# A change to a kernel

A Trainium2 kernel in raw Bass. Each change is traced through the code before it is run; then its result is given, and at the end why.

## The inputs

From the reference program:

~~~python
D_MODEL = 1024
BATCH = 1
SEQ = 256
DEPTH = 2
N_MIXERS = 3
NORM_EPS = 1e-6
ROPE_THETA = 500000.0
NEG_INF = -1e30
POS_OFFSET_MAX = 4096
DILATED_PAIRS = ((128, 1), (512, 4), (2048, 16))
A_GROUPS = len(DILATED_PAIRS)
A_HEAD_DIM = 128
A_HEADS = D_MODEL // A_HEAD_DIM
ROT_DIM = A_HEAD_DIM // 4
B_HEAD_DIM = 64
B_HEADS = D_MODEL // B_HEAD_DIM
B_DECAY_LORA = 64
B_ICLR_LORA = 64
B_GATE_LORA = 128
B_N_MU = 8
B_DECAY_SCALE = math.exp(-0.5)
B_GN_EPS = 64e-5
C_HEADS = D_MODEL // 64
C_Q_LORA = 384
C_KV_LORA = 128
C_NOPE = 64
C_ROPE = ROT_DIM
C_V = 64
Q_BLOCK = 128
D_FF = 2816
N_EXPERTS = 8
TOP_K = 2
D_FF_EXPERT = 3584
kernel_name = "hybrid_dilated_rwkv7_mla_moe_encoder"
~~~

The reference program's inputs, by name, type and shape:

~~~text
x: float32 [1, 256, 1024]
positions: int32 [1, 256]
ln_mix: float32 [2, 1024]
ln_ffn: float32 [2, 1024]
a_wqkv: float32 [1, 1024, 9216]
a_qk_norm: float32 [1, 2, 3, 128]
a_wo: float32 [1, 1024, 1024]
b_mu: float32 [1, 8, 1024]
b_wrkv: float32 [1, 3, 1024, 1024]
b_w0: float32 [1, 2, 1024]
b_w1: float32 [1, 2, 1024, 64]
b_w2: float32 [1, 2, 64, 1024]
b_a0: float32 [1, 2, 1024]
b_a1: float32 [1, 2, 1024, 64]
b_a2: float32 [1, 2, 64, 1024]
b_g1: float32 [1, 1024, 128]
b_g2: float32 [1, 128, 1024]
b_kk: float32 [1, 1024]
b_ka: float32 [1, 1024]
b_rk: float32 [1, 1024]
b_lnx: float32 [1, 2, 1024]
b_wo: float32 [1, 1024, 1024]
c_wa: float32 [0, 1024, 544]
c_qa_norm: float32 [0, 384]
c_kva_norm: float32 [0, 128]
c_wq_b: float32 [0, 384, 1536]
c_wkv_b: float32 [0, 128, 2048]
c_qk_norm: float32 [0, 2, 96]
c_wo: float32 [0, 1024, 1024]
f_w13: float32 [1, 1024, 5632]
f_w2: float32 [1, 2816, 1024]
m_router: float32 [1, 1024, 8]
m_w13: float32 [1, 8, 1024, 7168]
m_w2: float32 [1, 8, 3584, 1024]
~~~

## The kernel

This version passes the check below. Parts that the changes do not touch are left out, as marked.

~~~python
import collections
import math
from contextlib import ExitStack
import numpy as np
import concourse.bass as bass
from concourse import mybir
F32 = mybir.dt.float32
I32 = mybir.dt.int32
ALU = mybir.AluOpType
ACT = mybir.ActivationFunctionType
AX = mybir.AxisListType.X
P = 128
D = 1024
S = 256
T = S // P
KB = D // P
# ... lines 17 to 24 left out
EXPERTS = 8
RH = 64
RQ = 256
NQ = D // RQ
RHD = D // RH
COLS = (slice(0, RH), slice(RH, P))
QUADS = tuple(slice(32 * a, 32 * a + 32) for a in range(4))
# ... lines 32 to 50 left out
U_BWO = 2
U_DENSE = U_QKV + U_AWO + U_FF + U_RKV + U_BWO
U_EXPERT = 21
GE = FFE // 256
CAP = 96
OVER = 6
LIGHT = 64
RANK_AT = (0, 4, 1, 5, 2, 6, 3, 7)
IS_LIGHT = tuple(r >= 4 for r in RANK_AT)
ROOM = tuple(LIGHT if a else CAP for a in IS_LIGHT)
RUNS_AT = tuple((2 if a else 3) * (GE // 2) for a in IS_LIGHT)
RUNS0 = tuple(sum(RUNS_AT[:n]) for n in range(EXPERTS + 1))
RESULTS0 = tuple(2 + sum(1 if a and e < EXPERTS - 1 else 2 for e, a in enumerate(IS_LIGHT[:n])) for n in range(EXPERTS + 1))
assert IS_LIGHT[-1]
FULL = EXPERTS
C_ID = 0
C_FREQ = C_ID + P
C_TIE = C_FREQ + 16
C_HALF = C_TIE + 64
C_ROW = C_HALF + 2
# ... lines 71 to 77 stand in the diff
def constants():
    c = np.zeros((P, C_ALL), np.float32)
    mask = np.zeros((P, T * 512), np.float32)
    c[:, C_ID:C_ID + P] = np.eye(P)
    where = np.arange(S)
    token = (where % 16) * 16 + where // 64 + 4 * ((where // 16) % 4)
    for t in range(T):
        own = token[t * P:(t + 1) * P]
        near = np.abs(own[:, None] - token[None, :]) <= 64
        four = (own[:, None] - own[None, :]) % 4 == 0
        sixteen = (own[:, None] - own[None, :]) % 16 == 0
        mask[:, t * 512:(t + 1) * 512] = np.where(np.concatenate([near, four, sixteen], 1), 0.0, NEG)
    c[:, C_FREQ:C_FREQ + 16] = (np.float32(500000.0) ** (-np.arange(0, ROT, 2, dtype=np.float32) / np.float32(ROT)))[None]
    i = np.arange(P)
    r, q = i[:, None], i[None, :]
    same = r // BLK == q // BLK
    for n, m in enumerate([(r < q) & same, (r < q) & ~same, (r > q) & same, (r > q) & ~same, r <= q, r < q, r >= q, r > q]):
        c[:, C_TRI + n * P:C_TRI + (n + 1) * P] = m
    e = np.arange(8)
    c[:, C_TIE:C_TIE + 64] = (e[None, :] < e[:, None]).reshape(1, 64)
    c[:, C_HALF] = i < P // 2
    c[:, C_HALF + 1] = i >= P // 2
    c[:, C_ROW:C_ROW + P] = i[None, :]
    first, last = (i < P // 2)[:, None].astype(np.float32), (i >= P // 2)[:, None].astype(np.float32)
    for n, m in enumerate([(r <= q) - first, (r < q) - first, (r >= q) - last, (r > q) - last]):
        c[:, C_CEN + n * P:C_CEN + (n + 1) * P] = m
# ... lines 104 to 109 stand in the diff
        self.eng, self.sem, self.n = eng, sem, 0
    def link(self, ins):
        self.n += 1
        ins.then_inc(self.sem, 1)
        self.eng.wait_ge(self.sem, self.n)
def expert_plan(first):
    order, u = [], first
    for g in range(GE):
        order.append(("up", g, u)); u += 1
        if g >= 3 and g % 2:
            order.append(("down", (g - 3) // 2, u)); u += 1
    order.append(("down", GE // 2 - 1, u))
    return order
def build(nc, x_in, xp_in, pos_in, const_in, mask_in, vec_in, rows_in, qk_rows, qk_cols, wqkv, awo, wrkv, w0, w1, w2, a0, a1, a2,
          g1, g2, bwo, fw13, fw2, router, mw13, mw2, out):
    ctx = ExitStack()
    with ctx:
        arena = ctx.enter_context(nc.sbuf_tensor("arena", [P, WORDS], F32))
        ps = ctx.enter_context(nc.psum_tensor("ps", [P, 8, 512], F32))
        def sem(name):
            return ctx.enter_context(nc.semaphore(name))
# ... lines 131 to 133 left out
            def take(self, *shape, parts=P):
                n = math.prod(shape)
                v = arena[0:parts, self.at:self.at + n]
                self.at += n
                assert self.at <= self.end, (self.at, self.end)
                if len(shape) > 1:
                    names = "abcd"[:len(shape)]
                    v = v.rearrange(f"p ({' '.join(names)}) -> p {' '.join(names)}",
                                    **{n: s for n, s in zip(names, shape)})
                return v
        fixed = Region(0, WORDS)
        ring = [fixed.take(SLOT) for _ in range(R)]
        x = fixed.take(T, D)
        vec = fixed.take(96)
# ... lines 148 to 152 left out
        const = fixed.take(C_ALL)
        union = fixed.at
        masks_at = union - C_ALL + C_TRI
        ident = const[:, C_ID:C_ID + P]
        def tri(n):
            return const[:, C_TRI + n * P:C_TRI + (n + 1) * P]
        m = Region(union, WORDS)
        hT = m.take(KB, S)
# ... lines 161 to 163 left out
        attn = m.take(T, D)
# ... lines 165 to 167 left out
        sq = m.take(2, 512)
        rope_tmp = m.take(3, 4, ROT)
        probs = m.take(3, 512)
        pT = m.take(2, 4, P)
        cs = m.take(2, T, ROT)
        ang = m.take(4, T, 16)
        amask = m.take(T, 512)
        m = Region(RQ_SLOTS * SLOT, R * SLOT)
        w_sums = [[m.take(4, 256) for _ in range(3)] for _ in range(2)]
        tok_sums = [m.take(4, P) for _ in range(4)]
        m = Region(union, WORDS)
        assert m.take(KB, S).offset == hT.offset
        hidF = [m.take(16, S)]
        m = Region(m.at, m.at + 2560)
        hid = m.take(T, 256)
        sg = m.take(T, 256)
        up_0, up_1, gate_1, ff_first, ff_mid, ff_late = (m.take(256) for _ in range(6))
        m = Region(union, union + KB * S)
        hid_sums = [[m.take(2, P) for _ in range(4)] for _ in range(2)]
        m = Region(union + KB * S, union + KB * S + 16 * S)
# ... lines 188 to 194 stand in the diff
        place = m.take(T, EXPERTS + 1)
        place2 = m.take(T, 2 * EXPERTS)
        cmp_a = m.take(T, EXPERTS, EXPERTS)
        cmp_b = m.take(T, EXPERTS, EXPERTS)
        ones = m.take(P)
# ... lines 200 to 206 stand in the diff
        over_f = m.take(2 * OVER + 1)
        over_i = m.take(2 * OVER + 1).bitcast(I32)
        pick = m.take(2, T, P)
# ... lines 210 to 215 stand in the diff
        assert m.at <= WORDS - 3 * SLOT
        m = Region(WORDS - 3 * SLOT, WORDS)
        dense_slot, late_slot, tenth = (m.take(SLOT) for _ in range(3))
        LATE_AT = m.at - 2 * SLOT
        m = Region(masks_at, WORDS)
        masks_slot, moT_slot = (m.take(SLOT) for _ in range(2))
        ring += [late_slot, masks_slot, dense_slot, tenth, moT_slot]
        m = Region(union, WORDS)
        rkv = m.take(3, T, D)
        loraT = [m.take(S, parts=LORA + 1) for _ in range(4)]
        sgT = m.take(S)
        after_pre = m.at
        hP = m.take(KB, S + 2)
        hR = hP[:, :, 1:S + 1]
        after_pads = after_pre + 2 * KB
        d_f = m.take(KB, S)
        d_b = m.take(KB, S)
        d_c = m.take(KB, S)
        mx = m.take(2, KB, S)
        xn2 = mx[:, 0].rearrange("p k s -> p (k s)").rearrange("p (t d) -> p t d", t=T)
# ... lines 236 to 327 left out
            return (slice(0, P - edge), slice(edge, P))[side]
        def lanes_of(i):
            d, t = SETS[i]
            return (d * 2 + t) * 4
        def ar_of(q, i):
            return ar_late[q % 2][i // 2] if i % 2 else ar_early[i // 2]
        def mo_of(q, i):
            return mo_late[q % 2][i // 2] if i % 2 else mo_early[i // 2]
        slot_full = [sem(f"slot_full{i}") for i in range(R + 5)]
        in_x = [sem("in_x0"), sem("in_x1")]
        in_const, in_vec, in_small, in_mask, out_done = sem("in_ident"), sem("in_vec"), sem("in_small"), sem("in_mask"), sem("out_done")
        dve_step, pool_step = sem("dve_step"), sem("pool_step")
        rms_ss, rms_ms, rms_rt, rms_xn, rms_tp, rms_h = (sem("rms_" + n) for n in ("ss", "ms", "rt", "xn", "tp", "h"))
        half_ss, in_half = sem("half_ss"), sem("in_half")
        tables, qkgain = sem("tables"), sem("qkgain")
        proj_ready, proj_taken = sem("proj_ready"), sem("proj_taken")
        sums_ok, copied, combined = sem("operand_sums_ok"), sem("copied"), sem("combined")
        sq_ready, ms_ready, rt_ready, turned_in, rope_ready = (sem(n) for n in ("sq_ready", "ms_ready", "rt_ready", "ff_rows_turned_in", "rope_ready"))
        qkT_ps, qkT_sb = sem("qkT_ps"), sem("qkT_sb")
        sc_ps, masked, maxed, prob_rdy, pT_ps, pT_sb, o_ps, o_sb = (sem(n) for n in ("sc_ps", "masked", "maxed", "prob_rdy", "pT_ps", "pT_sb", "o_ps", "o_sb"))
# ... lines 348 to 353 stand in the diff
        pick_ok, pickT_ps, pickT_sb, picked_ps, picked_sb = (sem(n) for n in ("pick_ok", "pickT_ps", "pickT_sb", "picked_ps", "picked_sb"))
        up_ps, sge_sb, hide_sb, hidT_sb, down_ps, y_sb, back_ps, back_sb, last_half = (
            sem(n) for n in ("up_ps", "sge_sb", "hide_sb", "hidT_sb", "down_ps", "result_sb", "back_ps", "back_sb", "last_half"))
        in_lora, mix_ready, mix_ps, mix_sb, pad_ok = (sem(n) for n in ("in_lora", "mix_ready", "mix_ps", "mix_sb", "pad_ok"))
        rkv_ps, rkv_sb = sem("rkv_ps"), sem("rkv_sb")
        head_done = sem("head_done")
        gate_ps, gn_last, db_ready = (sem(n) for n in ("gate_ps", "gn_ms_then_rt", "db_ready"))
        in_par = sem("in_par")
        in_rowA = [sem("in_rowA0"), sem("in_rowA1")]
        in_rowB = [sem("in_rowB0"), sem("in_rowB1")]
        class Pair:
            def __init__(self, name):
                self.ps, self.sb = sem(name + "_ps"), sem(name + "_sb")
        def chain(q, late, d):
            return q * 4 + late * 2 + d + 1
        PAIR_AT = (0, 2, 1, 3)
        def at_pair(q, i):
            return q * 4 + PAIR_AT[i] + 1
        def at_set(q, i):
            return q * 4 + i + 1
# ... lines 374 to 382 left out
        in_router, router_ok = sem("in_router"), sem("router_gain_ok")
# ... lines 384 to 443 left out
        H_DONE = (16, 32, 48, 64)
# ... lines 445 to 462 left out
        def tokens_of(t, i):
            return hT[:, 4 * i:4 * i + 4, t * P:(t + 1) * P]
        def down_quarter(j, i, n):
            h = down_blocks(j)
            return unit(DN0 + j)[:, 0:2 * h * D].rearrange("p (k n) -> p k n", n=D)[:, h * i:h * i + h, 512 * n:512 * n + 512]
# ... lines 468 to 492 left out
        def _(sp):
# ... lines 494 to 500 left out
            def ff_unit(kind, u, w13, wd, ff, rows=512):
# ... lines 502 to 504 left out
                else:
                    n = rows // P
                    s = unit(u)[:, 0:n * D].rearrange("p (k n) -> p k n", n=D)
# ... lines 508 to 521 left out
            for u in range(U_QKV):
# ... lines 523 to 525 left out
                if u == 6:
                    sp.dma_start(const[:, C_TIE:C_ALL], const_in[:, C_TIE:C_ALL]).then_inc(in_mask, 16)
                    sp.dma_start(amask.rearrange("p t n -> p (t n)"), mask_in).then_inc(in_mask, 16)
                hg, g, kind = u // 9, u % 9 // 3, u % 3
                col = (kind * GROUPS + g) * D + hg * 512
# ... lines 531 to 549 left out
            def lora_params(q):
                c = q * RQ
                for j, (wj, w_bias) in enumerate(((w2[0], w0[0]), (w2[1], w0[1]), (a2[0], a0[0]), (a2[1], a0[1]))):
                    sp.dma_start(par_l[0:LORA, j], wj[:, c:c + RQ]).then_inc(in_par, 16)
                    sp.dma_start(par_l[LORA:LORA + 1, j], w_bias[c:c + RQ].unsqueeze(0)).then_inc(in_par, 16)
            sp.wait_ge(x_done, 4)
# ... lines 556 to 630 left out
            def first_free(u):
# ... lines 632 to 642 left out
                elif slot == 7:
                    sp.wait_ge(lg_ps, T)
# ... lines 645 to 679 left out
        def _(pe):
            mm = pe.matmul
            def run(o, pairs, **kw):
                for n, (a, b) in enumerate(pairs):
                    last = mm(o, a, b, start=(n == 0), stop=(n == len(pairs) - 1))
                return last
            def by_halves(o, pairs):
                for n, (a, b) in enumerate(pairs):
                    for c in COLS:
                        last = mm(o[c], a[:, c], b, start=(n == 0), stop=(n == len(pairs) - 1))
                return last
            def keep_warm(bank, times):
                for _ in range(times):
                    mm(ps[:, bank, 0:S], ident, const[:, 0:S], start=True, stop=True)
            def rms_transposes(n, src, t, banks):
# ... lines 695 to 698 left out
                for b in range(4):
                    if (n, t) == (2, 1):
                        pe.wait_ge(rms_h, H_DONE[1] + 2 * b + 2)
# ... lines 702 to 705 left out
            def x_transposes(t, ready):
                pe.wait_ge(*ready)
                for b in range(4):
                    for f in range(2):
                        c = (2 * b + f) * P
                        last = pe.transpose(ps[:, b, f * S + t * P:f * S + (t + 1) * P], x[:, t, c:c + P], ident)
                    last.then_inc(x_turned, 1)
# ... lines 713 to 718 left out
            def out_products(t, n, ks):
                w = unit(U_QKV + n).rearrange("p (k n) -> p k n", n=512)
                for k in ks:
                    last = mm(ps[:, OUT_BANK[2 * n + t], :], oT[:, k, t * P:(t + 1) * P], w[:, k, :], start=(k == 0), stop=(k == KB - 1))
                return last
            def two_rows_of_blocks(bank, a, b, start, stop):
                n = a.shape[1]
                for k in range(n):
                    last = mm(ps[:, bank, 0:b.shape[2]], a[:, k, :], b[:, k, :], start=(start and k == 0), stop=(stop and k == n - 1), skip_group_check=True)
# ... lines 728 to 736 left out
            def ff_first_unit(between):
                arrived(pe, FF0)
                w = unit(FF0).rearrange("p (k n) -> p k n", n=512)
                for t in range(T):
                    for k in range(KB):
                        pe.wait_ge(rms_h, H_DONE[0] + t * KB + max(k + 1, 2))
                        last = mm(ps[:, 2 * t, :], hT[:, k, t * P:(t + 1) * P], w[:, k, :], start=(k == 0), stop=(k == KB - 1))
# ... lines 744 to 821 left out
            for hg in range(HG):
# ... lines 823 to 832 left out
                def quarter_product(bank, a, b, start, stop):
                    for k in range(4):
                        last = mm(ps[:, bank, 0:256], a[:, k, :], b[:, k, :], start=(start and k == 0), stop=(stop and k == 3), skip_group_check=True)
                    return last
                def first_unit():
                    w = unit(0).rearrange("p (k n) -> p k n", n=512)
                    for half in range(2):
# ... lines 840 to 843 left out
                        for t in range(T):
                            for k in range(4 * half, 4 * half + 4):
                                pe.wait_ge(rms_h, KB * t + max(k + 1, 2))
                                last = mm(ps[:, 2 * t, :], hT[:, k, t * P:(t + 1) * P], w[:, k, :], start=(k == 0), stop=(k == KB - 1))
# ... lines 848 to 967 left out
            keep_warm(6, 7)
            rms_transposes(2, xn2, 1, (0, 1, 2, 3))
            keep_warm(6, 3)
            for n in range(2):
                arrived(pe, RKV0 + n)
            for k in range(KB):
                pe.wait_ge(mix_ready, k + 1)
                for n in range(2):
                    w = unit(RKV0 + n).rearrange("p (k n) -> p k n", n=512)
                    for t in range(T):
                        last = mm(ps[:, 4 + 2 * n + t, :], MIXES[0][2][:, k, t * P:(t + 1) * P], w[:, k, :], start=(k == 0), stop=(k == KB - 1))
# ... lines 979 to 981 left out
            for bank in range(2):
                pe.wait_ge(mix_ready, (2 * bank + 3) * KB)
                for k in range(KB):
                    for a, r in enumerate(COLS):
                        j = 2 * bank + a
                        last = mm(ps[r, bank, 0:S], lw1[:, (0, 2, 1, 3)[j], k, :], MIXES[j + 1][2][:, k, :], start=(k == 0), stop=(k == KB - 1))
# ... lines 988 to 1013 left out
            def cumulated(q, d):
                pe.wait_ge(za.sb, q * 4 + 2 * d + 2)
                cen = [const[:, C_CEN + (2 * d + n) * P:C_CEN + (2 * d + n + 1) * P] for n in range(2)]
# ... lines 1017 to 1020 left out
            def ends(q, d):
# ... lines 1022 to 1024 left out
                for pr in range(2):
                    last = run(ps[:, 2 * d, RQ + pr:RQ + pr + 1], [(sig[:, 1 - d, pr * P:(pr + 1) * P], const[:, C_HALF + d:C_HALF + d + 1])])
# ... lines 1027 to 1070 left out
            def add_y(t, h, lhsT, rhs, first=False, last=False):
                at = t * RQ + h * RH
                for c in COLS:
                    ins = mm(ps[c, 4, at:at + RH], lhsT[:, c], rhs, start=first, stop=last, skip_group_check=True)
# ... lines 1075 to 1111 left out
            def head_turn(q):
# ... lines 1113 to 1122 left out
                if not nq:
                    keep_warm(0, 7)
# ... lines 1125 to 1283 left out
                    for t in range(T):
                        c = (2 * b + f) * P
                        last = pe.transpose(ps[:, b, f * S + t * P:f * S + (t + 1) * P], mixo[:, t, c:c + P], ident)
                last.then_inc(oT_ps, 1)
            w = [unit(BWO0 + n).rearrange("p (k n) -> p k n", n=512) for n in range(2)]
            for n in range(2):
                arrived(pe, BWO0 + n)
            def out_part(n, ks):
                for t in range(T):
                    for k in ks:
                        mm(ps[:, 4 + 2 * n + t, :], moT[:, k, t * P:(t + 1) * P], w[n][:, k, :], start=(k == 0), stop=False)
            pe.wait_ge(head_done, NQ)
            mix_transposes(0)
            for b in (1, 2):
                mix_transposes(b)
                pe.wait_ge(oT_sb, 5 + b - 1)
                for n in range(2):
                    out_part(n, (2 * b - 2, 2 * b - 1))
            pe.wait_ge(oT_sb, 7)
            out_part(0, (4, 5))
            pe.wait_ge(head_done, NQ + 1)
# ... lines 1305 to 1318 stand in the diff
                        x_transposes(0, (x_done, 6))
# ... lines 1320 to 1328 stand in the diff
            run(ps[:, 5, 0:EXPERTS], [(tri(US), chosen[:, 0, :])])
            run(ps[:, 5, EXPERTS:2 * EXPERTS], [(tri(US), chosen[:, 1, :]), (ones, chosen[:, 0, :])]).then_inc(place_ps, 1)
            run(ps[:, 6, 0:EXPERTS], [(ones, chosen[:, 0, :]), (ones, chosen[:, 1, :])]).then_inc(place_ps, 1)
            def pick_transposes(c, b, chosen):
                pe.wait_ge(pick_ok, chosen * 2)
                for t in range(T):
                    last = pe.transpose(ps[:, 4, t * P:(t + 1) * P], pick[:, b, t, :], ident)
                last.then_inc(pickT_ps, 1)
            def gather_half(b, half, width, back=None):
                if half and back is not None:
                    pe.wait_ge(pickT_sb, back)
                for k in range(4):
                    f = (4 * half + k) * P
                    last = run(ps[:, (7, 4)[half], k * P:k * P + width], [(xn[:, t, f:f + P], pick[:, b, t, 0:width]) for t in range(T)])
                last.then_inc(picked_ps, 1)
            def scatter(results, b, back, width):
                pe.wait_ge(y_sb, results)
                pe.wait_ge(pickT_sb, back)
                for k in range(4):
                    t, h = k // 2, k % 2
                    run(ps[:, (4, 7, 0, 1)[k], :], [(pickT[0:width, b, t, :], yb[0:width, h * 512:(h + 1) * 512])]).then_inc(back_ps, 1)
            def expert(n, runs, results, light, c, b, plan, landed, between=None):
                per = 2 if light else 3
                def down_halves(g, w, first, end, rest=None):
                    for k in range(4):
                        if k == 2 and rest is not None:
                            rest()
                        for a, r in enumerate(COLS):
                            last = mm(ps[r, 5, :], hidT[:, g % 2, k, 0:64], w[:, k, a * 512:(a + 1) * 512],
                                      start=(first and k == 0), stop=(end and k == 3), skip_group_check=True)
                    return last
                def down_quarters(g, w, first, end):
                    for k in range(4):
                        for a, r in enumerate(QUADS):
                            last = mm(ps[r, 6, 0:256], hidT[:, g % 2, k, 64:CAP], w[:, k, a * 256:(a + 1) * 256],
                                      start=(first and k == 0), stop=(end and k == 3), skip_group_check=True)
                    return last
                pair = []
                for kind, g, u in plan:
# ... lines 1368 to 1372 left out
                    if kind == "up":
# ... lines 1374 to 1377 left out
                        for k in range(KB):
                            if g == 0 and k % 4 == 0:
                                pe.wait_ge(picked_sb, c * 2 + (k // 4 - 1))
                            for a, r in enumerate(COLS):
                                last = mm(ps[r, g % 4, 0:256], picked[:, b, k, 0:64], w[:, k, a * 256:(a + 1) * 256], start=(k == 0), stop=(k == KB - 1))
                        last.then_inc(up_ps, 1)
                        pair.append(w)
                        if g % 2 and not light:
# ... lines 1386 to 1389 left out
                            for k in range(KB):
                                for a, r in enumerate(QUADS):
                                    last = mm(ps[r, (7, 4)[p % 2], 0:256], picked[:, b, k, 64:CAP], pair[a % 2][:, k, a // 2 * 256:a // 2 * 256 + 256],
# ... lines 1393 to 1398 left out
                    else:
                        w = unit(u).rearrange("p (k n) -> p k n", n=D)
# ... lines 1401 to 1412 left out
            keep_warm(7, 1)
# ... lines 1414 to 1475 left out
        def _(act):
            act.dma_start(const[:, 0:C_TIE], const_in[:, 0:C_TIE]).then_inc(in_const, 16)
            act.dma_start(vec, vec_in).then_inc(in_vec, 16)
# ... lines 1479 to 1495 left out
            def heads_in(b):
                act.wait_ge(oT_ps, b + 1)
                for f in range(2):
                    last = act.activation(oT[:, 2 * b + f, :].rearrange("p (l q r) -> p r q l", q=4, r=4),
                                          ps[:, TURN_BANK[b], f * S:(f + 1) * S].rearrange("p (r q l) -> p r q l", r=4, q=4), ACT.Copy)
# ... lines 1501 to 1505 left out
            for hg in range(HG):
                def move(n, t):
                    kind, g = n % 3, n % 9 // 3
                    if kind < 2 and n >= hg * 9:
                        c = qk_tile(n, t)
                        act.wait_ge(qkT_ps, c + 1)
                        act.activation((qT, kT)[kind][:, g, :, t * P:(t + 1) * P],
                                       ps[:, 2 + c % 2, :].rearrange("p (h n) -> p h n", h=4), ACT.Copy,
# ... lines 1514 to 1525 left out
                def copy_first(n):
# ... lines 1527 to 1529 left out
                    act.activation(first_sum, ps[:, n % 2, 0:256], ACT.Copy, scale=x_scale(0)).then_inc(copied, 1)
                def copy_mid(n):
                    act.wait_ge(proj_ready, product(n, "S2"))
                    act.activation(mid_sum, ps[:, n % 2, 0:256], ACT.Copy, scale=x_scale(1)).then_inc(copied, 1)
                def copy_late(n):
                    act.wait_ge(proj_ready, product(n, "S1"))
                    act.activation(late_sum, ps[:, n % 2, 0:256], ACT.Copy, scale=x_scale(1)).then_inc(copied, 1)
                def copy_out(n):
                    act.wait_ge(proj_ready, product(n, "S4"))
                    act.activation(tile_half(n, 0, 1), ps[:, n % 2, 0:256], ACT.Copy, scale=x_scale(0)).then_inc(copied, 1)
# ... lines 1540 to 1543 left out
                for n in range(hg * 10, hg * 9 + 9):
                    if n == 0:
                        for t in range(T):
                            act.wait_ge(proj_ready, t + 1)
                            act.wait_ge(rms_rt, t + 1)
                            act.activation(qn[:, 0, t].rearrange("p h d -> p (h d)"), ps[:, 2 * t, :], ACT.Copy, scale=x_scale(t)).then_inc(copied, 1)
# ... lines 1550 to 1578 left out
                for j in range(8):
# ... lines 1580 to 1583 left out
                    act.activation(pT[:, c % 2].rearrange("p a b -> p (a b)"), ps[:, 2, :], ACT.Copy).then_inc(pT_sb, 1)
# ... lines 1585 to 1595 left out
            rms_squares(1, probs[:, 0:2].rearrange("p a b -> p (a b)"), (x_done, 2, 4))
            def ff_copied(dst, bank, count):
                act.wait_ge(proj_ready, count)
                act.activation(dst, ps[:, bank, 0:256], ACT.Copy).then_inc(copied, 1)
# ... lines 1600 to 1603 left out
            def ff_turned_in(i):
                act.wait_ge(turned_ps, i + 1)
                act.activation(hid_rows(i).rearrange("p f s -> p (f s)"), ps[:, 2 + i % 2, :], ACT.Copy).then_inc(turned_in, 1)
# ... lines 1607 to 1626 left out
            act.activation(down_first, ps[:, DOWN_BANK["P1"], :], ACT.Copy).then_inc(copied, 1)
            def mix_gain(t):
                for k in range(KB):
                    if k % 2 == 0:
                        act.wait_ge(rms_tp, 16 + 4 * t + k // 2 + 1)
                    act.activation(hR[:, k, t * P:(t + 1) * P], ps[:, k // 2, k % 2 * S + t * P:k % 2 * S + (t + 1) * P], ACT.Copy,
                                   scale=vec[:, KB + k:KB + k + 1]).then_inc(rms_h, 1)
# ... lines 1634 to 1636 left out
            act.activation(xn2[:, 1, 512:D], x[:, 1, 512:D], ACT.Square, accum_out=stat[:, 56:57]).then_inc(half_ss, 1)
# ... lines 1638 to 1641 left out
            def project_out(c):
                act.wait_ge(rkv_ps, c + 1)
                bank = 4 + c if c < 4 else 6 + c % 2
                act.activation(rkv[:, c // 4, c % 2, (c // 2 % 2) * 512:(c // 2 % 2 + 1) * 512], ps[:, bank, :], ACT.Copy).then_inc(rkv_sb, 1)
            for c in range(4):
                project_out(c)
            for j in range(5):
# ... lines 1649 to 1651 left out
                f = (ACT.Tanh, ACT.Copy, ACT.Tanh, ACT.Copy, ACT.Sigmoid)[j]
# ... lines 1653 to 1672 left out
            def operands_out(q, i):
                b = 2 * (i % 2)
                act.wait_ge(tA.ps, at_set(q, i))
                act.activation(ar_of(q, i).rearrange("p a b c -> p (a b c)"), ps[:, b, :], ACT.Copy).then_inc(tA.sb, 1)
                act.wait_ge(tB.ps, at_set(q, i))
                act.activation(bk[i].rearrange("p a b c -> p (a b c)"), ps[:, b + 1, :], ACT.Copy).then_inc(tB.sb, 1)
            def system_out(q, i):
# ... lines 1680 to 1683 left out
                act.activation(Xs[:, m0:m0 + 4, :].rearrange("p (a f) n -> p a f n", f=2),
                               ps[:, b:b + 2, 0:S].rearrange("p f (a n) -> p a f n", a=2), ACT.Copy).then_inc(X.sb, 1)
            def values_out(q, i):
# ... lines 1687 to 1689 left out
                act.activation(z0l[d] if i % 2 else z0e[d], src, ACT.Copy).then_inc(z0.sb, 1)
            def head_turn(q):
                nq = q + 1 if q + 1 < NQ else None
                at = [0]
                def out_of(s, late, d, dst, width=P, cols=None):
                    bank = 5 + at[0] % 3
                    at[0] += 1
                    if s:
                        cols = cols or slice(0, width)
                        act.wait_ge(s.ps, chain(q, late, d))
                        act.activation(dst[:, :, cols], ps[:, bank, 0:4 * width].rearrange("p (a b) -> p a b", b=width)[:, :, cols], ACT.Copy).then_inc(s.sb, 1)
# ... lines 1701 to 1740 left out
                act.activation(gate.rearrange("p t n -> p (t n)"), ps[:, 5 + 29 % 3, :], ACT.Copy).then_inc(gate_sb, 1)
# ... lines 1742 to 1745 left out
                act.activation(y_sum.rearrange("p t n -> p (t n)"), ps[:, 4, :], ACT.Copy).then_inc(Y.sb, 1)
# ... lines 1747 to 1753 left out
            powers(0, 1)
            project_out(6)
            end_powers(0, 0)
            end_powers(0, 1)
            project_out(7)
            for i in (0, 1):
                operands_out(0, i)
            for i in (0, 1):
                system_out(0, i)
            project_out(8)
            for i in (2, 3):
                operands_out(0, i)
            for i in (2, 3):
                system_out(0, i)
            for c in (9, 10, 11):
                project_out(c)
            for i in (0, 2, 1, 3):
                values_out(0, i)
            for q in range(NQ):
                head_turn(q)
# ... lines 1774 to 1780 stand in the diff
                for b in (2, 3):
# ... lines 1782 to 1788 stand in the diff
            act.wait_ge(lg_soft, 1)
            act.activation(logits.rearrange("p a b -> p (a b)"), logits.rearrange("p a b -> p (a b)"), ACT.Exp).then_inc(lg_soft, 1)
            def pickT_out(c, b):
                act.wait_ge(pickT_ps, c)
                act.activation(pickT[:, b].rearrange("p t n -> p (t n)"), ps[:, 4, 0:S], ACT.Copy).then_inc(pickT_sb, 1)
            def expert(n, runs, light, before_last=None):
                per = 2 if light else 3
                for j in range(per * (GE // 2)):
                    p = j // per
                    bank = (2 * p % 4, (2 * p + 1) % 4, (7, 4)[p % 2])[j % per]
                    act.wait_ge(up_ps, runs + (j + 1))
                    if j >= 2:
                        act.wait_ge(hide_sb, runs + (j - 1))
                    act.activation(sg_e[RH:P, j % 2, :], ps[0:RH, bank, 0:256], ACT.Silu).then_inc(sge_sb, 1)
                if before_last:
                    before_last()
                act.wait_ge(down_ps, n * (GE // 2) + GE // 2)
                act.wait_ge(back_ps, n * 4)
                for a, r in enumerate(COLS[:1] if n is EXPERTS - 1 else COLS):
                    last = act.activation(yb[0:RH, a * 512:(a + 1) * 512], ps[r, 5, :], ACT.Copy)
# ... lines 1809 to 1820 left out
        def _(dve):
# ... lines 1822 to 1831 left out
            def rms_scale(n, t, xn):
                dve.wait_ge(rms_ss, n * T + t + 1)
                c = 4 * n + t
                dve.tensor_scalar(stat[:, c:c + 1], stat[:, c:c + 1], 1.0 / D, EPS, ALU.mult, ALU.add).then_inc(rms_ms, 1)
                dve.wait_ge(rms_rt, n * T + t + 1)
                dve.tensor_scalar(xn[:, t, :], x[:, t, :], stat[:, c + 2:c + 3], None, ALU.mult).then_inc(rms_xn, 1)
            def rms_gain(n, t, gain, dst, banks):
                for b in range(4):
                    dve.wait_ge(rms_tp, 8 * n + 4 * t + b + 1)
                    for f in range(2):
                        k = 2 * b + f
                        dve.tensor_scalar(dst[:, k, t * P:(t + 1) * P], ps[:, banks[b], f * S + t * P:f * S + (t + 1) * P],
                                          vec[:, gain * KB + k:gain * KB + k + 1], None, ALU.mult).then_inc(rms_h, 1)
# ... lines 1845 to 1854 left out
            rms_gain(0, 0, 0, hT, (0, 1, 2, 3))
            rms_gain(0, 1, 0, hT, (4, 5, 6, 7))
            for t in range(T):
                dve.wait_ge(rms_ss, t + 1)
                dve.tensor_scalar(stat[:, t:t + 1], stat[:, t:t + 1], 1.0 / D, EPS, ALU.mult, ALU.add).then_inc(rms_ms, 1)
            dve.wait_ge(rms_h, H_DONE[0])
# ... lines 1861 to 1865 left out
            link(dve.tensor_tensor(ang[:, 1], const[:, C_FREQ:C_FREQ + 16].unsqueeze(1).broadcast_to([P, T, 16]),
                                   posf.unsqueeze(2).broadcast_to([P, T, 16]), ALU.mult))
# ... lines 1868 to 1905 left out
            def scaled_tile(n, t):
                if n % 3 < 2:
# ... lines 1908 to 1910 left out
                    dve.tensor_tensor(qn[:, n % 3, t], qn[:, n % 3, t],
                                      stat[:, b + 4:b + 8].unsqueeze(2).broadcast_to([P, 4, HEAD]), ALU.mult).then_inc(proj_taken, 1)
# ... lines 1913 to 1986 left out
            def add_to_x(n0, banks):
                def add(t, h):
                    dve.wait_ge(wo_ps, n0 + 2 * t + h + 1)
                    dve.tensor_tensor(x[:, t, h * 512:(h + 1) * 512], x[:, t, h * 512:(h + 1) * 512], ps[:, banks[2 * h + t], :], ALU.add).then_inc(x_done, 1)
                return add
            add_and_norm(1, add_to_x(0, OUT_BANK), attn, 2, hT, NORM_BANKS)
# ... lines 1993 to 2052 left out
            dve.wait_ge(rms_h, H_DONE[1])
# ... lines 2054 to 2112 left out
            link(dve.tensor_scalar(stat[:, 57:58], stat[:, 56:57], 1.0 / D, EPS, ALU.mult, ALU.add))
# ... lines 2114 to 2116 left out
            dve.tensor_scalar(stat[:, 9:10], stat[:, 9:10], 1.0 / D, stat[:, 57:58], ALU.mult, ALU.add).then_inc(rms_ms, 1)
# ... lines 2118 to 2120 left out
            for k in range(KB):
                dve.wait_ge(rms_h, H_DONE[1] + KB + k + 1)
                link(dve.tensor_tensor(d_c[:, k, :], hP[:, k, 0:S], hP[:, k, 2:S + 2], ALU.add))
                link(dve.scalar_tensor_tensor(d_c[:, k, :], d_c[:, k, :], 0.5, hR[:, k, :], ALU.mult, ALU.subtract))
                dve.scalar_tensor_tensor(MIXES[0][2][:, k, :], d_c[:, k, :], vec[:, 32 + k:33 + k], hR[:, k, :], ALU.mult, ALU.add).then_inc(mix_ready, 1)
            link(dve.tensor_tensor(d_f, hP[:, :, 0:S], hR, ALU.subtract))
            for j, (mu, src, dst) in enumerate(MIXES):
# ... lines 2128 to 2135 left out
                for k in range(KB):
                    dve.scalar_tensor_tensor(dst[:, k, :], src[:, k, :], vec[:, 32 + mu * KB + k:33 + mu * KB + k], hR[:, k, :],
# ... lines 2138 to 2140 left out
            def row_of(a, n):
                return a[:, n, :].unsqueeze(1).broadcast_to([P, T, RQ])
# ... lines 2143 to 2176 left out
            def over_pairs(mask):
                return tri(mask).unsqueeze(1).unsqueeze(1).broadcast_to([P, 2, 2, P])
            def by_pair(a):
                return a.rearrange("p (a f) n -> p a f n", f=2)
            def off_blocks(q, i):
                d, m0 = SETS[i][0], lanes_of(i)
                dve.wait_ge(X.sb, at_set(q, i))
                dve.tensor_tensor(mo_of(q, i), Xs[:, m0:m0 + 4, :], tri((LOFF, UOFF)[d]).unsqueeze(1).broadcast_to([P, 4, P]),
# ... lines 2185 to 2198 left out
            def inverse_rows(q, lo, hi):
# ... lines 2200 to 2205 left out
                for i in range(lo, hi):
                    p = prod[:, 0:2 * i * i].rearrange("p (b k j) -> p b k j", b=2, j=i)
                    link(dve.tensor_tensor(p, inv[:, :, 0:i, 0:i].rearrange("p b j k -> p b k j"),
                                           rows[:, :, i, 0:i].unsqueeze(2).broadcast_to([P, 2, i, i]), ALU.mult))
                    link(dve.tensor_reduce(inv[:, :, i, 0:i], p, AX, ALU.add))
            def times(dst, a, b):
                p = prod.rearrange("p (i k j) -> p i k j", i=HB, k=HB)
                link(dve.tensor_tensor(p, b.rearrange("p j k -> p k j").unsqueeze(1).broadcast_to([P, HB, HB, HB]),
                                       a.unsqueeze(2).broadcast_to([P, HB, HB, HB]), ALU.mult))
# ... lines 2215 to 2224 left out
            def head_turn(q):
# ... lines 2226 to 2264 left out
                for d in range(2):
                    for f in range(2):
                        r = slice(f * RH, f * RH + RH)
                        dve.tensor_tensor(S0[d][r, f::2, :], ps[r, 5 + 16 % 3, 2 * d * RH:2 * (d + 1) * RH].rearrange("p (a n) -> p a n", a=2),
                                          pm[q % 2][d][r].unsqueeze(2).broadcast_to([RH, 2, RH]), ALU.mult).then_inc(St.sb, 1)
# ... lines 2270 to 2324 left out
            def spread(n):
                return per_head(n).unsqueeze(3).broadcast_to([P, T, 4, RH])
            dve.wait_ge(head_done, NQ)
            dve.wait_ge(sum_ok, NQ + 1)
            dve.wait_ge(Y.sb, NQ)
            dve.wait_ge(in_rowB[q % 2], 32 * (q // 2 + 1))
            link(dve.tensor_reduce(per_head(16), heads(y), AX, ALU.add))
            link(dve.tensor_scalar(small[:, 16:24], small[:, 16:24], 1.0 / RH, None, ALU.mult))
            link(dve.tensor_tensor(heads(y), heads(y), spread(16), ALU.subtract))
            link(dve.tensor_tensor(w_, y, y, ALU.mult))
            link(dve.tensor_reduce(per_head(24), heads(w_), AX, ALU.add))
            dve.tensor_scalar(small[:, 24:32], small[:, 24:32], 1.0 / RH, GN_EPS, ALU.mult, ALU.add).then_inc(gn_last, 1)
            dve.wait_ge(gn_last, 2)
            link(dve.tensor_tensor(heads(y), heads(y), spread(32), ALU.mult))
            link(dve.tensor_tensor(y, y, last_row[0], ALU.mult))
            link(dve.tensor_tensor(y, y, last_row[1], ALU.add))
            link(dve.tensor_tensor(y, y, b_[q % 2], ALU.add))
            dve.wait_ge(gate_sb, NQ)
            dve.tensor_tensor(mixo[:, :, q * RQ:(q + 1) * RQ], y, gate, ALU.mult).then_inc(head_done, 1)
            def choose(b, where, used=None):
                if used is not None:
# ... lines 2346 to 2358 stand in the diff
                    dve.wait_ge(x_turned, 4 * t + b + 1)
                    dve.tensor_copy(hT[:, 2 * b:2 * b + 2, t * P:(t + 1) * P],
                                    ps[:, b, :].rearrange("p (f s) -> p f s", f=2)[:, :, t * P:(t + 1) * P]).then_inc(rms_h, 1)
            def mean_square(t):
                dve.wait_ge(rms_ss, 6 + t + 1)
                dve.tensor_scalar(stat[:, 12 + t:13 + t], stat[:, 12 + t:13 + t], 1.0 / D, EPS, ALU.mult, ALU.add).then_inc(rms_ms, 1)
            def logits_out(t):
                dve.wait_ge(rms_rt, 6 + t + 1)
                dve.wait_ge(lg_ps, t + 1)
                link(dve.tensor_scalar(logits[:, t, :], ps[:, 4 + 2 * t, 0:EXPERTS], stat[:, 14 + t:15 + t], None, ALU.mult))
            add(0, 0)
            add(0, 1)
            mean_square(0)
            add(1, 0)
            turned_out(0)
            add(1, 1)
            turned_out(1)
            mean_square(1)
            logits_out(0)
            logits_out(1)
            other = logits.unsqueeze(2).broadcast_to([P, T, EXPERTS, EXPERTS])
            own = logits.unsqueeze(3).broadcast_to([P, T, EXPERTS, EXPERTS])
            tie = const[:, C_TIE:C_TIE + 64].rearrange("p (a b) -> p a b", a=8)
            link(dve.tensor_tensor(cmp_a, other, own, ALU.is_gt))
            link(dve.tensor_tensor(cmp_b, other, own, ALU.is_equal))
            link(dve.tensor_tensor(cmp_b, cmp_b, tie.unsqueeze(1).broadcast_to([P, T, EXPERTS, EXPERTS]), ALU.mult))
# ... lines 2385 to 2395 left out
            dve.tensor_tensor(logits, logits, top.unsqueeze(2).broadcast_to([P, T, EXPERTS]), ALU.subtract).then_inc(lg_soft, 1)
# ... lines 2397 to 2400 left out
            link(dve.tensor_tensor(logits, logits, top.unsqueeze(2).broadcast_to([P, T, EXPERTS]), ALU.mult))
            def in_turn(dst, src):
                n = src.shape[1]
                link(dve.tensor_tensor(cmp_a[:, 0:n], turn_of.unsqueeze(1).broadcast_to([P, n, EXPERTS, EXPERTS]),
                                       src.unsqueeze(2).broadcast_to([P, n, EXPERTS, EXPERTS]), ALU.mult))
                link(dve.tensor_reduce(dst, cmp_a[:, 0:n], AX, ALU.add))
            def turns():
# ... lines 2408 to 2410 left out
                link(dve.tensor_tensor(keyed, counts, const[:, C_FORCE:C_FORCE + E], ALU.max))
                other, own = keyed.unsqueeze(1).broadcast_to([P, E, E]), keyed.unsqueeze(2).broadcast_to([P, E, E])
# ... lines 2413 to 2417 left out
                link(dve.tensor_tensor(turn_of, rank.unsqueeze(1).broadcast_to([P, E, E]),
                                       const[:, C_RANK:C_RANK + E].unsqueeze(2).broadcast_to([P, E, E]), ALU.is_equal))
                in_turn(expert_at[:, 0:1], const[:, C_ROW:C_ROW + E].unsqueeze(1))
# ... lines 2421 to 2425 left out
            def overflow_list():
                E, n = EXPERTS, OVER
                link(dve.tensor_copy(expert_at[:, 1], expert_at[:, 0]))
                in_turn(keyed.unsqueeze(1), counts.unsqueeze(1))
                for h in range(2):
                    over = full_e[:, 0, h * E:(h + 1) * E]
                    room = const[:, C_ROOM + h * E:C_ROOM + (h + 1) * E]
                    link(dve.tensor_tensor(place2[:, :, h * E:(h + 1) * E], p8, room.unsqueeze(1).broadcast_to([P, T, E]), ALU.subtract))
                    link(dve.tensor_tensor(over, keyed, room, ALU.is_gt))
                    link(dve.tensor_tensor(cmp_b[:, h], tie, over.unsqueeze(1).broadcast_to([P, E, E]), ALU.mult))
# ... lines 2436 to 2439 left out
                for j in range(n):
                    link(dve.scalar_tensor_tensor(full_e[:, 2], full_e[:, 1], float(j), full_e[:, 0], ALU.is_equal, ALU.mult))
                    link(dve.tensor_tensor(full_e[:, 3], full_e[:, 2], const[:, C_ROW:C_ROW + 2 * E], ALU.mult))
# ... lines 2443 to 2446 left out
            def gain_of(half, width):
                return vec[:, 3 * KB + 4 * half:3 * KB + 4 * half + 4].unsqueeze(2).broadcast_to([P, 4, width])
# ... lines 2449 to 2468 left out
            def first_turned(pair):
                for i in range(2):
                    q = RH + 32 * i
                    src = hid_e[q:q + 32, pair % 2, 0:2, :].rearrange("p a (f j c) -> p a f j c", j=4, c=32)
# ... lines 2473 to 2476 left out
            def last_turned(pair):
                last = None
                for a in range(2):
                    q = RH + 32 * a
                    src = hid_e[q:q + 32, pair % 2, 2, :].rearrange("p (f j c) -> p f j c", j=4, c=32)
# ... lines 2482 to 2485 left out
            def expert(n, runs, light, side=None):
                per = 2 if light else 3
                for p in range(GE // 2):
                    for i in range(per):
# ... lines 2490 to 2492 left out
                        dve.tensor_tensor(hid_e[RH:P, p % 2, i, :], sg_e[RH:P, j % 2, :], ps[RH:P, bank, 0:256], ALU.mult).then_inc(hide_sb, 1)
# ... lines 2494 to 2509 left out
                for a, r in enumerate(QUADS):
# ... lines 2511 to 2530 left out
            dve.tensor_copy(yb[0:RH, 512:D], ps[COLS[1], 5, :]).then_inc(y_sb, 1)
# ... lines 2532 to 2545 left out
        def _(pool):
# ... lines 2547 to 2561 left out
            for hg in range(HG):
                for j in range(18):
# ... lines 2564 to 2569 left out
                    def along(r):
                        return r.unsqueeze(1).broadcast_to([P, 4, r.shape[-1]])
# ... lines 2572 to 2585 left out
            pool.wait_ge(rms_h, H_DONE[2])
# ... lines 2587 to 2600 left out
            def spread(n):
                return per_head(n).unsqueeze(3).broadcast_to([P, T, 4, RH])
            def row_of(a, n):
                return a[:, n, :].unsqueeze(1).broadcast_to([P, T, RQ])
            def rkv_of(n, q):
                return rkv[:, n, :, q * RQ:(q + 1) * RQ]
            def add_up(n, src):
# ... lines 2608 to 2611 left out
                link(pool.tensor_tensor(per_head(n).unsqueeze(3), v[:, :, :, 0:1], v[:, :, :, 1:2], ALU.add))
# ... lines 2613 to 2672 left out
def kernel(**inputs):
# ... lines 2674 to 2679 left out
    given = {
        "x": a["x"][0],
        "xp": a["x"][0].reshape(16, 4, 4, D).transpose(2, 1, 0, 3).reshape(S, D),
        "pos": a["positions"][0].reshape(16, 4, 4).transpose(2, 1, 0).reshape(T, P).T,
        "const": constants()[0],
        "mask": constants()[1],
        "vec": by_feature(np.concatenate([a["ln_mix"], a["ln_ffn"], a["b_mu"][0]])),
# ... lines 2687 to 2692 left out
        "router": a["m_router"][0],
        "mw13": a["m_w13"][0].reshape(EXPERTS, KB, P, 2, GE, 256).transpose(0, 4, 2, 1, 3, 5).reshape(EXPERTS, GE, P, SLOT),
        "mw2": a["m_w2"][0].reshape(EXPERTS, GE // 2, 4, P, D).transpose(0, 1, 3, 2, 4).reshape(EXPERTS, GE // 2, P, SLOT),
# ... lines 2696 to 2699 left out
    out = nc.dram_tensor("out", (S, D), F32, kind="ExternalOutput").ap()
    build(nc, *args, out)
    r = run_bass_kernel_spmd(nc, [given], core_ids=[0])
    return r.results[0]["out"].reshape(1, S, D)
~~~

## The check

Each version is built for the chip and then run in the instruction-level simulator with its race detector on. The run must end, and the outputs must be finite and agree with the reference within bounds. A version can fail by a data race, a semaphore race, a deadlock, NaN or inf, wrong values, a read of memory that it has not written, or a refusal by the build. The simulator fills memory that was never written with NaN and refuses most reads of bytes that still belong to an earlier tile. The race detector takes semaphore waits and drains, with what follows from them, as order. Queue order serves between TensorE's matmuls and transposes, except in the row-tile case below; on another engine it does not order a compute instruction's write after an earlier compute instruction's read, whatever the distance. It also counts as data races, when nothing orders them, two engines on one PSUM bank and 32-partition quadrant, reads included; two matmuls from different row tiles of one tiling mode into one bank and quadrant; and two Pool instructions in which different Q7 cores both read or both write the same 16 partitions, the cores being counted from each operand's start partition. A wait on an engine's compute instruction covers its earlier compute instructions. Most reads of SBUF or PSUM bytes last written under another tensor's name are refused, padding included.

## Change 1, to the kernel above

~~~diff
--- before.py
+++ after.py
@@ -71,7 +71,8 @@
 C_RANK = C_ROW + P
 C_ROOM = C_RANK + EXPERTS
 C_FORCE = C_ROOM + 2 * EXPERTS
-C_TRI = C_FORCE + EXPERTS
+C_SUM = C_FORCE + EXPERTS
+C_TRI = C_SUM + EXPERTS
 C_CEN = C_TRI + 8 * P
 C_ALL = C_CEN + 4 * P
 U16, UOFF, L16, LOFF, UI, US, LI, LS = range(8)
@@ -104,6 +105,7 @@
     c[:, C_RANK:C_RANK + EXPERTS] = np.array(RANK_AT)[None]
     c[:, C_ROOM:C_ROOM + 2 * EXPERTS] = np.concatenate([np.array(ROOM), np.array(ROOM) + CAP])[None]
     c[:, C_FORCE] = 4.0 * S
+    c[:, C_SUM:C_SUM + EXPERTS] = i[:, None] % 32 == e[None, :]
     return c, mask
 class Steps:
     def __init__(self, eng, sem):
@@ -188,7 +190,6 @@
         down_first, down_mid, down_late = (m.take(512) for _ in range(3))
         m = Region(masks_at + 2 * SLOT, WORDS)
         xn = m.take(T, D)
-        rw = m.take(KB, EXPERTS)
         logits = m.take(T, EXPERTS)
         chosen = m.take(T, EXPERTS)
         comb = m.take(T, 2 * EXPERTS + 1)
@@ -200,7 +201,7 @@
         counts = m.take(EXPERTS)
         keyed = m.take(EXPERTS)
         rank = m.take(EXPERTS)
-        turn_of = rw
+        turn_of = m.take(EXPERTS, EXPERTS)
         expert_at = m.take(2, EXPERTS)
         expert_no = m.take(EXPERTS).bitcast(I32)
         full_e = m.take(4, 2 * EXPERTS)
@@ -210,6 +211,8 @@
         pickT = m.take(2, T, P)
         picked = m.take(2, KB, CAP)
         hid_e = m.take(2, 3, 256)
+        rw = hid_e.rearrange("p a b n -> p (a b n)")[:, D:D + 32 * KB].rearrange("p (k e) -> p k e", e=32)
+        lgT = hid_e.rearrange("p a b n -> p (a b n)")[:, D + 32 * KB:D + 32 * KB + S]
         sg_e = m.take(2, 256)
         hidT = m.take(2, 4, CAP)
         yb = m.take(D)
@@ -348,6 +351,7 @@
         oT_ps, oT_sb = sem("oT_ps"), sem("oT_sb")
         wo_ps, x_done = sem("wo_ps"), sem("x_done")
         turned_ps, sg_sb, hid_sb, dn_ps, dn_taken = (sem(n) for n in ("ff_rows_turned", "sg_sb", "hid_sb", "dn_ps", "dn_taken"))
+        lgT_ps, lgT_sb, pad_rw = sem("lgT_ps"), sem("lgT_sb"), sem("pad_rw")
         lg_ps, lg_soft = sem("lg_ps"), sem("lg_shifted_then_exp")
         chosen_ok, place_ps, order_ok = (sem(n) for n in ("chosen_ok", "place_then_total_ps", "expert_order_then_overflow_ok"))
         x_turned, x_turned_sb = sem("x_turned"), sem("x_turned_sb")
@@ -1305,14 +1309,16 @@
             mix_transposes(3)
             out_part(1, (4, 5))
             pe.wait_ge(oT_sb, 8)
+            def logit_sums():
+                pe.wait_ge(rms_h, H_DONE[2] + 4)
+                for k in range(KB):
+                    if k >= 4:
+                        pe.wait_ge(x_turned_sb, k // 2 + 1)
+                    last = mm(ps[QUADS[k % 4], 7, 0:S], rw[:, k, :], hT[:, k, :], start=(k < 4), stop=(k >= 4), skip_group_check=True)
+                last.then_inc(lgT_ps, 1)
             def router_logits(t):
-                for k in range(KB):
-                    if k < 4:
-                        pe.wait_ge(rms_h, H_DONE[2] + 2 * t + k // 2 + 1)
-                    else:
-                        pe.wait_ge(x_turned_sb, 2 * t + k // 2 - 1)
-                    last = mm(ps[:, 4 + 2 * t, 0:EXPERTS], hT[:, k, t * P:(t + 1) * P], rw[:, k, :], start=(k == 0), stop=(k == KB - 1))
-                last.then_inc(lg_ps, 1)
+                pe.wait_ge(lgT_sb, 1)
+                mm(ps[:, 4 + 2 * t, 0:EXPERTS], lgT[:, t * P:(t + 1) * P], const[:, C_SUM:C_SUM + EXPERTS], start=True, stop=True).then_inc(lg_ps, 1)
             for t in range(T):
                 for n in range(2):
                     if (t, n) == (1, 1):
@@ -1320,9 +1326,13 @@
                     for k in (6, 7):
                         last = mm(ps[:, 4 + 2 * n + t, :], moT[:, k, t * P:(t + 1) * P], w[n][:, k, :], start=False, stop=(k == KB - 1))
                     last.then_inc(wo_ps, 1)
-            pe.wait_ge(router_ok, 1)
+            pe.wait_ge(router_ok, 2)
+            keep_warm(6, 2)
+            x_transposes(1, (x_done, 8))
+            keep_warm(5, 1)
+            logit_sums()
+            keep_warm(5, 1)
             router_logits(0)
-            x_transposes(1, (x_done, 8))
             router_logits(1)
             keep_warm(7, 5)
             pe.wait_ge(chosen_ok, 1)
@@ -1774,7 +1784,7 @@
             for b in range(4):
                 if b == 3:
                     act.wait_ge(head_done, NQ + 1)
-                    act.dma_start(rw, router.rearrange("(k p) n -> p k n", p=P)).then_inc(in_router, 16)
+                    act.dma_start(rw[:, :, 0:EXPERTS], router.rearrange("(k p) n -> p k n", p=P)).then_inc(in_router, 16)
                 act.wait_ge(oT_ps, 5 + b)
                 act.activation(moT[:, 2 * b:2 * b + 2, :].rearrange("p a s -> p (a s)"), ps[:, b, :], ACT.Copy).then_inc(oT_sb, 1)
             def x_turned_out(t):
@@ -1782,7 +1792,11 @@
                     act.wait_ge(x_turned, 4 * t + b + 1)
                     act.activation(hT[:, 2 * b:2 * b + 2, t * P:(t + 1) * P],
                                    ps[:, b, :].rearrange("p (f s) -> p f s", f=2)[:, :, t * P:(t + 1) * P], ACT.Copy).then_inc(x_turned_sb, 1)
+            def logits_turned():
+                act.wait_ge(lgT_ps, 1)
+                act.activation(lgT, ps[:, 7, 0:S], ACT.Copy).then_inc(lgT_sb, 1)
             rms_squares(3, d_b.rearrange("p k s -> p (k s)")[:, 0:D], (x_done, 6, 8), x_turned_out)
+            logits_turned()
             for t in range(T):
                 act.wait_ge(rms_rt, 6 + t + 1)
                 act.activation(xn[:, t, :], x[:, t, :], ACT.Copy, scale=stat[:, 14 + t:15 + t]).then_inc(rms_xn, 1)
@@ -2346,13 +2360,14 @@
                     dve.wait_ge(picked_ps, used)
                 for t in range(T):
                     dve.tensor_scalar(pick[:, b, t, :], const[:, C_ROW:C_ROW + P], where(t), None, ALU.is_equal).then_inc(pick_ok, 1)
+            dve.memset(rw[:, :, EXPERTS:32], 0.0).then_inc(router_ok, 1)
             link(dve.memset(ones, 1.0))
             dve.memset(comb, 0.0)
             dve.memset(place, 4.0 * S)
             dve.memset(yb[:, 0:512], 0.0).then_inc(y_sb, 1)
             dve.memset(yb[:, 512:D], 0.0).then_inc(y_sb, 1)
             dve.wait_ge(in_router, 16)
-            dve.tensor_tensor(rw, rw, vec[:, 3 * KB:4 * KB].unsqueeze(2).broadcast_to([P, KB, EXPERTS]), ALU.mult).then_inc(router_ok, 1)
+            dve.tensor_tensor(rw[:, :, 0:EXPERTS], rw[:, :, 0:EXPERTS], vec[:, 3 * KB:4 * KB].unsqueeze(2).broadcast_to([P, KB, EXPERTS]), ALU.mult).then_inc(router_ok, 1)
             add = add_to_x(4, (4, 5, 6, 7))
             def turned_out(t):
                 for b in (0, 1):
~~~

### Trace

1. Hunks in diff order.
 - `C_SUM` is inserted before `C_TRI`: 8 more const columns, and everything from `C_TRI` on moves by 8 words.
 - `constants()` fills `C_SUM` with `i % 32 == e`.
 - The `rw` take of 64 words goes; `turn_of` takes 64 words of its own.
 - `rw` [P, 8, 32] and `lgT` [P, 256] become views inside `hid_e`.
 - New semaphores: `lgT_ps`, `lgT_sb`, `pad_rw`.
 - PE: `logit_sums` writes bank 7 by quadrants, and `router_logits` writes banks 4 and 6 from `lgT`.
 - PE order: `router_ok` 2, warm bank 6, `x_transposes(1)`, warm bank 5, sums, warm bank 5, logits 0 and 1.
 - ACT: the router DMA targets `rw[:, :, 0:EXPERTS]`; a new `logits_turned` copies bank 7 to `lgT`.
 - DVE: a memset of the padding of `rw`, and the gain product on 8 of 32 columns, each incrementing `router_ok`.

2. Views. `hid_e` holds 2*3*256 = 1536 words. `rw` takes 1024 to 1279 (32*8 = 256) and `lgT` takes 1280 to 1535. Both fit and are disjoint. In that region 64 words leave and 64 enter, and its base moves by 8 words. The values of `WORDS`, `SLOT` and `R` are left out, so the assert cannot be summed; the growth is 32 bytes per partition.

3. Is `C_SUM` loaded and kept? `const_in[:, C_TIE:C_ALL]` covers it. The later `masks_slot` begins at `masks_at`, which is the start of `C_TRI`, after `C_SUM`. Closed.

4. Arithmetic. For k = 0, `mm(ps[QUADS[0], 7, 0:S], rw[:, 0, :], hT[:, 0, :], start=True)` has a 32-column stationary operand and writes partitions 0 to 31. k = 3 writes partitions 96 to 127. k = 4 returns to partitions 0 to 31 with start False, and k = 7 ends at 96 to 127. The Trainium skill's PSUM page says a start clears the bank only on the quadrants written, so the four starts do not disturb each other. Each quadrant holds the products k and k+4. All are column tiles over 128 rows, so no row tiles meet. Row 32a+e then carries expert e, and rows with e from 8 to 31 are zero from the memset. `lgT` times `C_SUM` adds the four quadrants: [128 tokens, 8], the same logits. Correct.

5. Are the operands of `logit_sums` ready? `turned_out` raises `rms_h` by 2 per t from 48; the wait for 52 covers k 0 to 3 for both t. ACT's `x_turned_sb` is 1, 2 after t = 0 and 3, 4 after t = 1. k = 4 waits for 3 (b = 2, t = 1) and k = 6 waits for 4. Both halves are present.

6. `rw` writers. The DMA writes columns 0:8 and the memset writes 8:32, so they are disjoint. The product waits for `in_router` 16. PE waits for `router_ok` 2, the product's increment, which follows the memset on DVE. Whether older users of the bytes now under `rw` are finished at the memset depends on regions left out; no fault is shown by the printed lines.

7. Banks used by the new matmuls. Output products for (t, n) sit in bank 4+2n+t. DVE's `add(0,0)`, `add(0,1)`, `add(1,0)`, `add(1,1)` read 4, 6, 5, 7. `keep_warm(6, 2)` comes after `x_transposes(0, (x_done, 6))`, so the bank 6 read is complete. Bank 5 and bank 7 writes come after the wait for `x_done` 8, so those reads are complete. ACT's read of bank 7 precedes `lgT_sb` 1, which `router_logits(0)` waits for, and `keep_warm(7, 5)` follows. Banks 4 and 6 are then read by `logits_out` under `lg_ps`. Closed.

8. Removed waits. The old `router_logits(0)` stood before `x_transposes(1)` and waited, for t = 0, on `rms_h` 49 and 50 and on `x_turned_sb` 1 and 2. Besides guarding `hT`, these told PE that the t = 0 reads of banks 0 to 3 had finished. Now `x_transposes(1, (x_done, 8))` comes first. It writes `ps[:, b, f * S + P:f * S + 2P]` for b = 0 to 3: the same four banks, all quadrants. What orders the t = 0 reads before it?

9. Banks 0 and 1 are read by DVE in `turned_out(0)`. The DVE order is `add(1, 0)`, `turned_out(0)`, `add(1, 1)`, and `add(1, 1)` gives `x_done` 8. A wait on an engine's compute instruction covers its earlier compute instructions, so banks 0 and 1 are closed.

10. Banks 2 and 3 are read by ACT in `x_turned_out(0)`, from `ps[:, b, :]` at columns t*P of each half, incrementing `x_turned_sb` to 1 and 2. The first PE wait on that semaphore is now in `logit_sums`, after the transposes. The columns differ, yet the bank and quadrants are the same, and the PSUM page says two engines on one bank and quadrant collide even on disjoint columns.

11. Does another route exist? `router_ok` 2 comes from DVE work after `in_router`, and ACT issues that DMA before its `moT` copies end, so it cannot cover a later ACT read. `x_done` 8 follows DVE's `mean_square(0)`, which waits for `rms_ss` 7, the ACT square of t = 0. That covers `x_turned_out(0)` only if the callback runs before that square. The body of `rms_squares` is left out. `mean_square(1)`, with `rms_ss` 8, comes after `add(1, 1)` and cannot help. `turned_out(0)` waits only on `x_turned`, a PE count. With the square first, as its name and its place ahead of the statistics suggest, no chain joins ACT's reads of banks 2 and 3 to the new PE writes. The two `keep_warm` products only spend time and give no order.

12. Remaining places. `lgT_sb` needs `lgT_ps`, which needs `x_turned_sb` 4 and `rms_h` 52; all of these are issued before `logits_turned` on ACT, and DVE's `mean_square(1)` precedes `logits_out`. No cycle. `pad_rw` is unused and harmless. `hid_e` is rewritten only by expert work after the logits, and those depend on `lg_ps` 2, after PE's last read of `lgT` and `rw`.

13. Weighing. Arithmetic, counts and the new buffers hold. The moved `x_transposes(1)` lost the wait on `x_turned_sb` 2, and its writes to banks 2 and 3 appear unordered with ACT's t = 0 copies. The one reservation is the unprinted order inside `rms_squares`. The forecast is a data race on a PSUM bank between TensorE and ScalarE.

Verdict before the run: it fails with a data race (chance of passing: 24 in 100).

### Result

The version failed with a data race.

~~~text
PsumBankConflict: PSUM bank conflict (core 0): PE WRITE(ps) and the earlier Activation READ(ps) both use PSUM bank 2, partitions 0-31, and nothing orders them: the earlier instruction is Activation instruction #516 and engine PE is only synchronized with Activation instructions through #515.
Prior Instruction I-11865 : ACT Activation wait:S[x_turned]>=3 out=[dt.float32@arena_set+29924:[[57048, 128], [256, 2], [1, 128]]] in=[dt.float32@ps_set+1024:[[4096, 128], [256, 2], [1, 128]], 0, 1, 0] func=ActivationFunctionType.Copy  update:S[x_turned_sb]++1
Current Instruction I-5724 :  PE Matmult out=[dt.float32@ps_set+1152:[[4096, 128], [1, 128]]] in=[dt.float32@arena_set+26986:[[57048, 128], [1, 128]], dt.float32@arena_set+26112:[[57048, 128], [1, 128]]] start_tensor_calc=True stop_tensor_calc=True is_transpose=True tile_size=(128, 128) tile_position=(0, 0) 
~~~

## Trying a fix

Steps 8, 10 and 11 found it: ACT #516, which waits for `x_turned` 3, is the b = 2, t = 0 copy; PE, synchronized through #515, writes bank 2 at `1152`, t = 1. Both copies need `x_turned_sb` 2 before `x_transposes(1, ...)`, covering bank 3 too.

~~~diff
--- before.py
+++ after.py
@@ -1329,4 +1329,5 @@
             pe.wait_ge(router_ok, 2)
             keep_warm(6, 2)
+            pe.wait_ge(x_turned_sb, 2)
             x_transposes(1, (x_done, 8))
             keep_warm(5, 1)
~~~

The count 2 is reached only after ACT's t = 0 copies of banks 2 and 3; `x_done` 8 already covers DVE's copies of banks 0 and 1. Those copies need only the t = 0 transposes, issued earlier, so no cycle appears. The remaining risk is a later fault around the `lgT` and `rw` bytes inside `hid_e`, or router values shifted by the new summing order. The printed waits cover the later bank uses, so passing is likely. Chance of passing: 86 in 100.

The patched version passed the check.

The run confirms that the added wait orders the named ScalarE copy before the transposes, though the patched version was not run on a chip. The patch cures the fault with one wait and gives up only the overlap of those copies with the moved transposes; every part of the change stays. The forecast's "need only the t = 0 transposes" guesses at the left-out body of `rms_squares`; the run shows no deadlock.

## Why change 1 failed

Before the change `router_logits(0)` stood in front of `x_transposes(1, (x_done, 8))`, and its waits for `x_turned_sb` 1 and 2, meant for `hT`, also protected the banks.

The deciding rule is in the check and on the Trainium skill's PSUM page: two engines may not use one bank and quadrant at once, even at disjoint columns. That page measures a TensorE write against a ScalarE read as an error with wrong data read. A chip would be harmed whenever the two overlap; this timing was not run.

The trace in hindsight. Steps 8 to 11 decided it: the lost waits, banks 0 and 1 closed through `x_done` 8, banks 2 and 3 left open.

Step 12 is false in "all of these are issued before `logits_turned` on ACT". The `rms_h` increments from 49 to 52 come from VectorE's `turned_out`; only the `x_turned_sb` ones are ScalarE's. The absence of a cycle still holds.

Step 11 guessed at the unprinted order inside `rms_squares`. The message settles that `x_done` 8 does not cover the b = 2 copy; that the last covered ScalarE instruction is the square for t = 0 is likely. The region sum in step 2 and the older users in step 6 rested on left-out lines; the patched version keeps both as they were, and it passed.

To carry over. When a TensorE block that waits on other engines' copies is moved behind a later PSUM write, check for each bank and each reading engine whether a remaining wait still covers the last read, since the removed wait may have guarded the banks as well as its own operands.
